# A change to a kernel

A Trainium2 kernel in Tile. Each change is traced through the code before it is run; then its result is given, and at the end why.

## The inputs

From the reference program:

~~~python
D_MODEL = 1024
BATCH = 1
SEQ = 1024
DEPTH = 1
GRID_W = 64
NA_HEAD_DIM = 64
NA_WIDTH = D_MODEL // 2
NA_HEADS = NA_WIDTH // NA_HEAD_DIM
NA_WIN_H = 8
NA_WIN_W = 16
GLA_HEADS = 4
GLA_KEY_WIDTH = D_MODEL // 4
GLA_VAL_WIDTH = D_MODEL // 2
GLA_DK = GLA_KEY_WIDTH // GLA_HEADS
GLA_DV = GLA_VAL_WIDTH // GLA_HEADS
GLA_GATE_RANK = 16
GLA_GATE_TAU = 16.0
GLA_CHUNK = 64
D_FF = 2816
ALPHA = (2 * DEPTH) ** 0.25
BETA = (8 * DEPTH) ** -0.25
LN_EPS = 1e-5
RMS_EPS = 1e-6
IN_SIZES = (NA_WIDTH, NA_WIDTH, NA_WIDTH,
            GLA_KEY_WIDTH, GLA_KEY_WIDTH,
            GLA_VAL_WIDTH, GLA_VAL_WIDTH,
            GLA_GATE_RANK, GLA_GATE_RANK,
            D_MODEL, D_MODEL)
N_IN = 3 * NA_WIDTH + 2 * GLA_KEY_WIDTH + 2 * GLA_VAL_WIDTH + 2 * GLA_GATE_RANK + 2 * D_MODEL
kernel_name = "hybrid_na_gla_macaron_deepnorm"
_drawn_inputs = setup_inputs
def setup_inputs(seed: int = 0) -> dict:
    key = jax.random.key(seed)
    ks = jax.random.split(key, 24)
    L, D, F = DEPTH, D_MODEL, D_FF
    nrm = lambda k, shape, scale: jax.random.normal(k, shape, jnp.float32) * scale
    col_scale = jnp.concatenate([jnp.full((sz,), BETA if i in (2, 5) else 1.0, jnp.float32)
                                 for i, sz in enumerate(IN_SIZES)])
    return {
        "x": nrm(ks[0], (BATCH, SEQ, D), 1.0),
        "ffn1_w_gate": nrm(ks[1], (L, D, F), D ** -0.5),
        "ffn1_w_up": nrm(ks[2], (L, D, F), D ** -0.5),
        "ffn1_w_down": nrm(ks[3], (L, F, D), BETA * F ** -0.5),
        "ln1_g": 1.0 + nrm(ks[4], (L, D), 0.02),
        "ln1_b": nrm(ks[5], (L, D), 0.02),
        "w_in": nrm(ks[6], (L, D, N_IN), D ** -0.5) * col_scale,
        "na_rpb": nrm(ks[7], (L, NA_HEADS, 2 * NA_WIN_H - 1, 2 * NA_WIN_W - 1), 0.02),
        "gla_w_dec2": nrm(ks[8], (L, 2, GLA_GATE_RANK, GLA_KEY_WIDTH), GLA_GATE_RANK ** -0.5),
        "gla_b_dec": nrm(ks[9], (L, 2, GLA_KEY_WIDTH), 0.01),
        "gla_norm_g": 1.0 + nrm(ks[10], (L, GLA_DV), 0.02),
        "w_branch_na": nrm(ks[11], (L, NA_WIDTH, D), NA_WIDTH ** -0.5),
        "w_branch_gla": nrm(ks[12], (L, GLA_VAL_WIDTH, D), GLA_VAL_WIDTH ** -0.5),
        "w_out": nrm(ks[13], (L, D, D), BETA * D ** -0.5),
        "ln2_g": 1.0 + nrm(ks[14], (L, D), 0.02),
        "ln2_b": nrm(ks[15], (L, D), 0.02),
        "ffn2_w_gate": nrm(ks[16], (L, D, F), D ** -0.5),
        "ffn2_w_up": nrm(ks[17], (L, D, F), D ** -0.5),
        "ffn2_w_down": nrm(ks[18], (L, F, D), BETA * F ** -0.5),
        "ln3_g": 1.0 + nrm(ks[19], (L, D), 0.02),
        "ln3_b": nrm(ks[20], (L, D), 0.02),
    }
def setup_inputs(seed=0):
    import zlib
    import numpy as np
    out = dict(_drawn_inputs(seed))
    spreads = {}
    factors = {'ln1_g': 2.734,
     'na_rpb': 200.0,
     'gla_w_dec2': 3.431,
     'gla_b_dec': 50.86,
     'gla_norm_g': 21.801,
     'ln2_g': 2.842,
     'ln2_b': 2.844,
     'ln3_g': 22.753,
     'ln3_b': 23.683,
     'ln1_b': 3.271}
    for name, (base, spread) in spreads.items():
        noise = np.random.default_rng([zlib.crc32(name.encode()), seed]).standard_normal(out[name].shape)
        drawn = base * np.exp(spread * noise) if base else spread * noise
        out[name] = __import__('jax').numpy.asarray(drawn.astype(out[name].dtype))
    for name, factor in factors.items():
        out[name] = (out[name] * factor).astype(out[name].dtype)
    return out
~~~

## The kernel

This version passes the check below. Parts that the changes do not touch are left out, as marked.

~~~python
from contextlib import ExitStack
import numpy as np
import concourse.bass as bass
import concourse.tile as tile
from concourse import mybir
from concourse._compat import with_exitstack
F32 = mybir.dt.float32
F32R = mybir.dt.float32r
BF16 = mybir.dt.bfloat16
U32 = mybir.dt.uint32
AF = mybir.ActivationFunctionType
ALU = mybir.AluOpType
AX = mybir.AxisListType
PSUM = bass.MemoryType.PSUM
DRAM = bass.MemoryType.DRAM
P = 128
D = 1024
S = 1024
KD = D // P
HF = 512
FT = 22
BLOCKS = ((0, 6), (6, 6), (12, 6), (18, 4))
ALPHA = float(np.float32(2.0 ** 0.25))
LN_EPS = 1e-5
RMS_EPS = 1e-6
NEG = -1.0e30
HOIST = 100
WARM = 15
GLA_D0 = 6.0
GLA_T0 = 23.7
GLA_DT = 31.1
GLA_OUT = (21.4, 30.7, 30.7, 42.7)
NA_T0 = 3.3
FIRST = (1, 2, 4, 8)
STEP = 0.65
LAGS_A = (5.0, 9.5, 8.0, 2.0)
LAGS_B = (2.6, 5.5, 4.7, 1.3)
LAGS_3A = (5.0, 8.0, 9.2, 1.7)
LAGS_3B = (5.0, 7.0, 5.7, 0.2)
GAP_3A = 2.0
GAP_3B = 0.5
LAGS_2A = (7.3, 8.4, 5.6, 2.0)
LAGS_2B = (2.7, 6.1, 3.9, 1.0)
LN_POOL = (1, 2, 3, 5)
COL0 = (0, 8, 24, 40)
COLW = (24, 32, 32, 24)
BOFF = (0, 288, 288, 672)
NBIAS = 960
@with_exitstack
def hybrid_layer(ctx, tc, xT, wg1, wu1, wd1, wg2, wu2, wd2, wcol, wnv, wgv, wdl, wgate,
                 wbr, wout, lnp, bias, dec2, bdec, ng, ident_d, masks_d, ln3, outT, outN):
    nc = tc.nc
    ln_lags = {(0, 0): (LAGS_A, 2.0), (0, 1): (LAGS_B, 0.0),
               (2, 0): (LAGS_3A, GAP_3A), (2, 1): (LAGS_3B, GAP_3B)}
    def pool(stack, name, bufs=1, space=None):
        kw = dict(name=name, bufs=bufs)
        if space is not None:
            kw["space"] = space
        if space is not DRAM:
            kw["reuse_waits"] = "tile"
        return stack.enter_context(tc.tile_pool(**kw))
    cpool = pool(ctx, "cpool")
    xpool = pool(ctx, "xpool", 32)
    apool = pool(ctx, "apool", 16)
    wpool = pool(ctx, "wpool", 4)
    lp = pool(ctx, "lp")
    dense = pool(ctx, "dense", 4, PSUM)
    aux = pool(ctx, "aux", 1, PSUM)
    PE = mybir.EngineType.PE
    dram = pool(ctx, "dram", 1, DRAM)
    uid = [0]
    def nm(s):
        uid[0] += 1
        return f"{s}_{uid[0]}"
    def const(shape, dt, src, name):
        t = cpool.tile(shape, dt, tag=name, name=name)
        nc.sync.dma_start(t, src)
        return t
    def load_w(src, n, resident=False, ahead=HOIST):
        raw = wpool.tile([P, n], F32, tag="raw", name=nm("raw"), bufs=2)
        if resident:
            wh, wl = xpool.tile([P, n], F32R, tag="x", name=nm("wh")), \
                xpool.tile([P, n], F32R, tag="x", name=nm("wl"))
        else:
            wh = wpool.tile([P, n], F32R, tag="wh", name=nm("wh"))
            wl = wpool.tile([P, n], F32R, tag="wl", name=nm("wl"))
        with tc.high_priority(offset=ahead):
            nc.sync.dma_start(raw, src)
            nc.scalar.activation(wh, raw, AF.Copy)
            nc.vector.tensor_tensor(wl, raw, wh.bitcast(F32), ALU.subtract)
        return wh, wl
    def mm_steps(ps, w, rhs):
        wh, wl = w
        m = ps.shape[0]
        n = len(rhs)
        for k in range(n):
            xh, xl = rhs[k]
            a = wh[:, k * m:(k + 1) * m]
            nc.tensor.matmul(ps, a, xh, start=k == 0, stop=False)
            nc.tensor.matmul(ps, a, xl, start=False, stop=False)
            nc.tensor.matmul(ps, wl[:, k * m:(k + 1) * m], xh, start=False, stop=k == n - 1)
            yield STEP * ps.shape[-1] / HF
    def dps(shape=(P, HF)):
        return dense.tile(list(shape), F32, tag="d", name=nm("d"))
    def split(src, hi, lo):
        nc.scalar.activation(hi, src, AF.Copy)
        nc.vector.tensor_tensor(lo, src, hi.bitcast(F32), ALU.subtract)
    def xtile(s):
        return xpool.tile([P, HF], F32R, tag="x", name=nm(s))
    def atile(dt=F32):
        return apool.tile([P, HF], dt, tag="a", name=nm("a"))
    x = [[None, None] for _ in range(KD)]
    xr = [[None, None] for _ in range(KD)]
    def load_x(k, h):
        raw = atile()
        nc.sync.dma_start(raw, xT[k, :, h * HF:(h + 1) * HF])
        hi, lo = xtile("xh"), xtile("xl")
        split(raw, hi, lo)
        x[k][h] = (hi, lo)
        xr[k][h] = raw
    wz = cpool.tile([P, HF], BF16, tag="wz", name="wz")
    nc.vector.memset(wz, 1.0)
    pz = aux.tile([P, HF], F32, tag="o", name="pz", bufs=1)
    for _ in range(WARM):
        nc.tensor.matmul(pz, wz[:, :P], wz, start=True, stop=True)
    raw = wpool.tile([P, D], F32, tag="raw", name=nm("raw"), bufs=2)
    first = [wpool.tile([P, D], F32R, tag=t, name=nm(t)) for t in ("wh", "wl")]
    c0 = 0
    for c1 in FIRST:
        w = slice(c0 * P, c1 * P)
        nc.sync.dma_start(raw[:, w], wg1[0, :, w])
        split(raw[:, w], first[0][:, w], first[1][:, w])
        for k in range(c0, c1):
            load_x(k, 0)
        c0 = c1
    first = (tuple(first), load_w(wu1[0], D, ahead=0))
    for k in range(KD):
        load_x(k, 1)
    ident = const([P, P], F32, ident_d, "ident")
    lnt = const([P, 48], F32, lnp, "lnp")
    ones = cpool.tile([P, P], F32, tag="ones", name="ones")
    nc.gpsimd.memset(ones, 1.0)
    ones_r = cpool.tile([P, P], F32R, tag="ones_r", name="ones_r")
# ... lines 144 to 146 left out
    def at(delay, fn):
        uid[0] += 1
        pending.append((clock[0] + delay, uid[0], fn))
        pending.sort(key=lambda e: e[:2])
    def run(*streams):
        for st_ in streams:
            for cost in st_:
                clock[0] += cost
                while pending and pending[0][0] <= clock[0]:
                    pending.pop(0)[2]()
    def flush():
        while pending:
            clock[0] = max(clock[0], pending[0][0])
            pending.pop(0)[2]()
    def hoist():
        return tc.high_priority(offset=HOIST)
    class Norm:
        def __init__(self, n, idx, eps, sums, tmp, sink, lags, gap=0.0):
            self.z, self.n, self.g0, self.eps = [], n, idx * 16, eps
            self.sums, self.tmp_, self.sink, self.lags, self.gap = sums, tmp, sink, lags, gap
            self.pc = None
            self.done = 0
        def tmp(self, dt=F32):
            return self.tmp_(dt)[:, :self.n]
        def pst(self, tag, bufs=1):
            return aux.tile([P, HF], F32, tag=tag, name=nm("pl"), bufs=bufs)[:, :self.n]
        def add(self, z):
            self.z.append(z)
            d = len(self.z) - 1
            if d == 0:
                self.s = self.sums()[:, :self.n]
                self.q = self.sums()[:, :self.n]
            elif d == 1:
                nc.vector.tensor_tensor(self.s, self.z[0], z, ALU.add)
            elif d < 4:
                nc.vector.tensor_tensor(self.s, self.s, z, ALU.add)
                if d == 3:
                    self.sr = self.tmp(F32R)
                    nc.scalar.activation(self.sr, self.s, AF.Copy)
                    at(self.lags[0], self.shift)
            if self.pc is not None:
                self.centre()
        def shift(self):
            self.pc = self.pst("o")
            nc.tensor.matmul(self.pc, ones_r, self.sr, start=True, stop=True)
            nc.vector.scalar_tensor_tensor(self.s, self.pc, -4.0 / 512, self.s, ALU.mult, ALU.add)
            self.centre()
        def centre(self):
            while self.done < len(self.z):
                d, z = self.done, self.z[self.done]
                nc.vector.scalar_tensor_tensor(z, self.pc, -1.0 / 512, z, ALU.mult, ALU.add)
                if d == 0:
                    nc.scalar.activation(self.q, z, AF.Square)
                else:
                    sq = self.tmp()
                    nc.scalar.activation(sq, z, AF.Square)
                    (nc.gpsimd if d in LN_POOL else nc.vector).tensor_tensor(
                        self.q, self.q, sq, ALU.add)
                if d > 3:
                    nc.vector.tensor_tensor(self.s, self.s, z, ALU.add)
                self.done += 1
            if self.done == KD:
                at(self.lags[1], self.stats)
        def stats(self):
            with hoist():
                self.stats_()
        def stats_(self):
            nt4 = self.n // P
            sm = lp.tile([P, 8, 4], F32, tag="ln_sm", name=nm("ln_sm"), bufs=1)
            dl, ve, sd, r0, t1, r, ex, dl2 = (sm[:, i, :nt4] for i in range(8))
            for src, dst, tag in ((self.s, dl, "pt"), (self.q, ex, "o")):
                st = self.pst(tag)
                for t in range(nt4):
                    nc.tensor.transpose(st[:, t * P:(t + 1) * P], src[:, t * P:(t + 1) * P],
                                        ident)
                nc.vector.tensor_reduce(dst, st.rearrange("p (t e) -> p t e", e=P), axis=AX.X,
                                        op=ALU.add)
                if dst is dl:
                    nc.vector.tensor_scalar(dl2, dl, 2.0 / D, None, ALU.mult)
                    nc.vector.tensor_scalar(dl, dl, 1.0 / D, None, ALU.mult)
                    nc.vector.tensor_tensor(t1, dl, dl, ALU.mult)
                    nc.vector.tensor_scalar(t1, t1, -1.0, self.eps, ALU.mult, ALU.add)
            nc.vector.scalar_tensor_tensor(ve, ex, 1.0 / D, t1, ALU.mult, ALU.add)
            nc.scalar.activation(sd, ve, AF.Sqrt)
            nc.vector.reciprocal(r0, sd)
            nc.vector.tensor_tensor(r0, r0, ve, ALU.mult)
            nc.vector.tensor_tensor(sd, sd, r0, ALU.add)
            nc.vector.reciprocal(r, sd)
            self.dg = []
            for eng, v in ((nc.vector, None), (nc.gpsimd, dl2)):
                dg = self.sums()[:, :self.n]
                for t in range(nt4):
                    eng.tensor_scalar(dg[:, t * P:(t + 1) * P], ident, r[:, t:t + 1],
                                      2.0 if v is None else v[:, t:t + 1], ALU.mult, ALU.mult)
                self.dg.append(dg)
            at(self.lags[2], self.scale)
        def spread(self, i):
            n = self.n
            if n == HF:
                ps = self.pst("s", 2)
            elif i == 0:
                self.both = aux.tile([P, HF], F32, tag="s", name=nm("pl"), bufs=2)
                ps = self.both[:, :n]
            else:
                ps = self.both[:, n:2 * n]
            nc.tensor.matmul(ps, ones, self.dg[i], start=True, stop=True)
            if i == 0:
                self.pr = [ps]
            else:
                self.pr.append(ps)
        def scale(self):
            self.spread(0)
            at(self.lags[3], self.scale2)
        def scale2(self):
            self.spread(1)
            for d in range(KD):
                if self.gap:
                    at(d * self.gap, lambda d=d: self.apply(d))
                else:
                    self.apply(d)
        def apply(self, d):
            z, g = self.z[d], self.g0 + d
            nc.vector.tensor_tensor(z, z, self.pr[0], ALU.mult)
            nc.vector.tensor_tensor(z, z, self.pr[1], ALU.subtract)
            nc.scalar.activation(z, z, AF.Identity, scale=lnt[:, g:g + 1],
                                 bias=lnt[:, g + 8:g + 9])
            self.sink(d, z)
    class TokenNorm:
        def __init__(self, eps, tmp, alloc, gb):
            self.z, self.eps, self.tmp_, self.gb = [], eps, tmp, gb
            self.w = [alloc() for _ in range(4)]
            sm = lp.tile([P, 8, 4], F32, tag="ln_sm", name=nm("ln_sm"), bufs=1)
            (self.s0, self.q0, self.s1, self.q1, self.nc, self.mean, self.e, self.ve, self.sd,
             self.r0, self.r, self.dl) = (sm[:, i // 2, 2 * (i % 2):2 * (i % 2) + 2]
                                         for i in range(12))
        def add(self, z):
            self.z.append(z)
            if len(self.z) == KD - 2:
                self.part(0, [aux.tile([P, HF], F32, tag=t, name=nm("tz"), bufs=1)
                              for t in ("pt", "o")])
            elif len(self.z) == KD:
                with hoist():
                    self.finish()
        def part(self, i, ps):
            for d in range(4):
                for t in range(2):
                    nc.tensor.transpose(ps[t][:, d * P:(d + 1) * P],
                                        self.z[4 * i + d][:, t * P:(t + 1) * P], ident)
            s, q = ((self.s0, self.q0), (self.s1, self.q1))[i]
# ... lines 296 to 302 left out
            if i == 0:
                self.ps = [ps]
                nc.vector.tensor_scalar(self.e, q, 0.25 / D, self.eps / 4, ALU.mult, ALU.add)
            else:
                self.ps.append(ps)
        def finish(self):
            self.part(1, [dps() for _ in range(2)])
            V, dl, e = nc.vector, self.dl, self.e
            V.tensor_tensor(self.mean, self.s0, self.s1, ALU.add)
            V.tensor_scalar(self.mean, self.mean, 1.0 / D, None, ALU.mult)
            V.tensor_tensor(dl, self.s1, self.s0, ALU.subtract)
            V.scalar_tensor_tensor(dl, dl, -0.25 / D / D, dl, ALU.mult, ALU.mult)
            V.tensor_tensor(e, e, dl, ALU.add)
            V.scalar_tensor_tensor(self.ve, self.q1, 0.25 / D, e, ALU.mult, ALU.add)
            nc.scalar.activation(self.sd, self.ve, AF.Sqrt)
            V.reciprocal(self.r0, self.sd)
            V.tensor_tensor(self.r0, self.r0, self.ve, ALU.mult)
            V.tensor_tensor(self.sd, self.sd, self.r0, ALU.add)
            V.reciprocal(self.r, self.sd)
        def apply(self):
            for i in range(4):
                t, c = i % 2, i // 2
                nc.vector.scalar_tensor_tensor(self.w[i], self.ps[c][t], self.mean[:, t:t + 1],
                                               self.gb[c], ALU.subtract, ALU.mult)
            for i in range(4):
                t, c = i % 2, i // 2
                w = self.w[i]
                if i == 1:
                    nc.scalar.activation(w, w, AF.Copy, scale=self.r[:, t:t + 1])
                    nc.gpsimd.tensor_tensor(w, w, self.gb[2 + c], ALU.add)
                else:
                    nc.vector.scalar_tensor_tensor(w, w, self.r[:, t:t + 1], self.gb[2 + c],
                                                   ALU.mult, ALU.add)
                nc.sync.dma_start(outN[t * P:(t + 1) * P, c * HF:(c + 1) * HF], w)
    def to_x(xn, h):
        def sink(d, y):
            hi, lo = xtile("xh"), xtile("xl")
            nc.scalar.activation(hi, y, AF.Copy)
            nc.gpsimd.tensor_tensor(lo, y, hi.bitcast(F32), ALU.subtract)
            xn[d][h] = (hi, lo)
        return sink
    def tagged(pl, tags, bufs):
        c = [0]
        def alloc(dt=F32):
            c[0] += 1
            t = tags[c[0] % len(tags)]
            return pl.tile([P, HF], dt, tag=t, name=nm(t), bufs=bufs)
        return alloc
    def stage():
        return lp.tile([P, HF], F32, tag="sl", name=nm("sl"), bufs=2)
    class Ffn:
        def __init__(self, stack, x, xr, hs, wg, wu, wd, idx):
            self.x, self.xr, self.hs, self.wg, self.wu, self.wd = x, xr, hs, wg, wu, wd
            self.idx = idx
            self.hp = pool(stack, "hp", 14)
            self.T = [[None] * 4 for _ in range(4)]
            self.acc = [[None, None] for _ in range(KD)]
            self.ht = [[None, None] for _ in range(FT)]
            self.sums = tagged(self.hp, ("hh", "hl"), 14)
            self.tmp = tagged(self.hp, ("hr",), 7)
        def sr(self):
            return self.hp.tile([P, HF], F32, tag="sr", name=nm("sr"), bufs=4)
        def hpair(self):
            return (self.hp.tile([P, HF], F32R, tag="hh", name=nm("hh")),
                    self.hp.tile([P, HF], F32R, tag="hl", name=nm("hl")))
        def sums_of(self, i):
            b11, b12 = self.xr[i]
            b21, b22 = self.xr[i + 4]
            t1, t2, t3, t4 = (self.sr() for _ in range(4))
            outs = [self.hpair(), self.hpair()]
            nc.vector.tensor_tensor(t1, b12, b11, ALU.subtract)
            split(t1, *outs[0])
            nc.vector.tensor_tensor(t2, b22, t1, ALU.subtract)
            split(t2, *outs[1])
            nc.vector.tensor_tensor(t3, b22, b12, ALU.subtract)
            nc.vector.tensor_tensor(t4, b21, t2, ALU.subtract)
            outs += [(atile(F32R), atile(F32R)) for _ in range(2)]
            split(t3, *outs[2])
            split(t4, *outs[3])
            for n in range(4):
                self.T[n][i] = outs[n]
        def glu(self, f, ws, h, c0=0, cn=HF, spill=False):
            cs = slice(c0, c0 + cn)
            rhs = [(a[:, cs], b[:, cs]) for a, b in (self.x[k][h] for k in range(KD))]
            pg = dps()[:, :cn]
            yield from mm_steps(pg, ws[0], rhs)
            pu = dps()[:, :cn]
            yield from mm_steps(pu, ws[1], rhs)
            with hoist():
                sl = stage()[:, :cn]
                nc.scalar.activation(sl, pg, AF.Silu)
                hr = self.tmp()[:, :cn]
                nc.vector.tensor_tensor(hr, pu, sl, ALU.mult)
            if spill:
                nc.sync.dma_start(self.hs[f, :, h * HF:(h + 1) * HF], hr)
                return
            if c0 == 0:
                self.ht[f][h] = self.hpair()
            hi, lo = self.ht[f][h]
            split(hr, hi[:, cs], lo[:, cs])
        def gate_up(self, f):
            return load_w(self.wg[f], D), load_w(self.wu[f], D)
        def factors(self, f):
            rg = wpool.tile([P, D], F32, tag="raw", name=nm("raw"), bufs=2)
            ru = wpool.tile([P, D], F32, tag="raw", name=nm("raw"), bufs=2)
            c = wpool.tile([P, D], F32R, tag="wh", name=nm("wh")), \
                wpool.tile([P, D], F32R, tag="wl", name=nm("wl"))
            e = wpool.tile([P, D], F32R, tag="wh", name=nm("wh")), \
                wpool.tile([P, D], F32R, tag="wl", name=nm("wl"))
            lo, hi = slice(0, HF), slice(HF, D)
            with tc.high_priority(offset=HOIST):
                nc.sync.dma_start(rg, self.wg[f])
                nc.sync.dma_start(ru, self.wu[f])
                split(rg, *c)
                s1, s2, s3, s4 = (self.sr() for _ in range(4))
                p1, p2, p4 = (self.hpair() for _ in range(3))
                nc.vector.tensor_tensor(s1, ru[:, lo], ru[:, hi], ALU.add)
                split(s1, *p1)
                nc.vector.tensor_tensor(s2, s1, rg[:, lo], ALU.subtract)
                split(s2, *p2)
                split(ru[:, hi], *(t[:, lo] for t in e))
                nc.vector.tensor_tensor(s4, rg[:, hi], s2, ALU.subtract)
                split(s4, *p4)
                nc.vector.tensor_tensor(s3, rg[:, lo], ru[:, lo], ALU.subtract)
                split(s3, *(t[:, hi] for t in e))
            part = lambda w, sl_: tuple(t[:, sl_] for t in w)
            return dict(a11=part(c, lo), a12=part(c, hi), a22=part(e, lo), s3=part(e, hi),
                        s1=p1, s2=p2, s4=p4)
        def product(self, ps, w, rhs, first=False):
            wh, wl = w
            for k in range(4):
                xh, xl = rhs[k]
                a = wh[:, k * P:(k + 1) * P]
                sg = dict(skip_group_check=not first)
                nc.tensor.matmul(ps, a, xh, start=first and k == 0, stop=False, **sg)
                nc.tensor.matmul(ps, a, xl, start=False, stop=False, **sg)
                nc.tensor.matmul(ps, wl[:, k * P:(k + 1) * P], xh, start=False, stop=k == 3,
                                 **sg)
                yield STEP
        def blocks(self, fs):
            x, T = self.x, self.T
            b11, b21, b22 = ([x[k + o][h] for k in range(4)]
                             for o, h in ((0, 0), (4, 0), (4, 1)))
            prev = None
            for f in [*fs, None]:
                if f is not None:
                    w = self.factors(f)
                    X = dps()
                    yield from self.product(X, w["a11"], b11, True)
                    s1 = self.tmp()
                    with hoist():
                        nc.scalar.activation(s1, X, AF.Copy)
                    Y = dps()
                    yield from self.product(Y, w["a12"], b21, True)
                    with hoist():
                        nc.vector.tensor_tensor(s1, Y, s1, ALU.add)
                        nc.scalar.activation(s1, s1, AF.Silu)
                if prev:
                    g, pX, p1, p2, p5, pw = prev
                    yield from self.product(pX, pw["s3"], T[2])
                    with hoist():
                        nc.vector.tensor_tensor(p5, pX, p5, ALU.add)
                        nc.vector.tensor_tensor(p2, p2, p5, ALU.mult)
                    nc.sync.dma_start(self.hs[g, :, HF:], p2)
                if f is not None:
                    Z = dps()
                    yield from self.product(Z, w["s1"], T[0], True)
                    s5 = self.tmp()
                    with hoist():
                        nc.scalar.activation(s5, Z, AF.Copy)
                    yield from self.product(X, w["s2"], T[1])
                    s2 = self.tmp()
                    with hoist():
                        nc.scalar.activation(s2, X, AF.Copy)
                if prev:
                    yield from self.product(pX, pw["a22"], T[3])
                    with hoist():
                        nc.vector.tensor_tensor(p1, pX, p1, ALU.mult)
                    nc.sync.dma_start(self.hs[g, :, :HF], p1)
                if f is not None:
                    yield from self.product(Z, w["s4"], b22)
                    with hoist():
                        nc.vector.tensor_tensor(s2, Z, s2, ALU.add)
                        nc.scalar.activation(s2, s2, AF.Silu)
                    prev = f, X, s1, s2, s5, w
        def down(self, b, d, w, h, c0=0, cn=HF):
            f0, n = BLOCKS[b]
            ps = dps()[:, :cn]
            yield from mm_steps(ps, w, [(a[:, c0:c0 + cn], b[:, c0:c0 + cn]) for a, b in
                                        (self.ht[f][h] for f in range(f0, f0 + n))])
            x = self.x
            with hoist():
                if b == 0:
                    a = self.acc[d][h] = atile()
                    nc.vector.scalar_tensor_tensor(a, x[d][h][0].bitcast(F32), 2 * ALPHA, ps,
                                                   ALU.mult, ALU.add)
                    nc.vector.scalar_tensor_tensor(a, x[d][h][1].bitcast(F32), 2 * ALPHA, a,
                                                   ALU.mult, ALU.add)
                else:
                    a = self.acc[d][h][:, c0:c0 + cn]
                    nc.vector.tensor_tensor(a, a, ps, ALU.add)
        def fetch(self, f, halves=(0, 1)):
            for h in halves:
                raw = self.tmp()
                self.ht[f][h] = self.hpair()
                with tc.high_priority(offset=HOIST):
                    nc.sync.dma_start(raw, self.hs[f, :, h * HF:(h + 1) * HF])
                    split(raw, *self.ht[f][h])
        def down_block(self, b):
            f0, n = BLOCKS[b]
            for hs in ((0,), (1,)) if b == 0 else ((0, 1),):
                for f in range(f0, f0 + n):
                    self.fetch(f, hs)
            step = 2 if b == 0 else 1
            for d in range(0, KD, step):
                ws = [load_w(self.wd[e, :, f0 * P:(f0 + n) * P], n * P)
                      for e in range(d, d + step)]
                for h in range(2):
                    for e, w in enumerate(ws):
                        run(self.down(b, d + e, w, h))
        def go(self, first, parts, sink_of):
            head = 2
            w2 = []
            for f in (0, 1):
                ws = first if f == 0 and first else self.gate_up(f)
                run(self.glu(f, ws, 0, spill=True))
                w2.append(ws)
            for f in (0, 1):
                run(self.glu(f, w2[f], 1, spill=True))
            for i in range(4):
                self.sums_of(i)
            last = len(BLOCKS) - 1
            f0, n = BLOCKS[last]
            run(self.blocks(range(head, f0 + 1)))
            for b in range(last):
                self.down_block(b)
            self.fetch(f0)
            for f in range(f0 + 1, f0 + n):
                run(self.glu(f, self.gate_up(f), 0))
            run(self.glu(f0 + 1, self.gate_up(f0 + 1), 1))
            wr = [load_w(self.wd[d, :, f0 * P:(f0 + n) * P], n * P, True) for d in range(KD)]
            ws = {}
            idx, acc, tmp, sums = self.idx, self.acc, self.tmp, self.sums
            for h, c0, cn in parts:
                if h == 1:
                    for f in range(f0 + 2, f0 + n):
                        ws[f] = self.gate_up(f) if c0 == 0 else ws[f]
                        run(self.glu(f, ws[f], 1, c0, cn))
                if c0:
                    ln = TokenNorm(4 * LN_EPS, tmp, sums, gb)
                    nc.scalar.activation(ln.sd[:, 0:1], ones[:, 0:1], AF.Sqrt)
                    for d in range(KD):
                        run(self.down(last, d, wr[d], h, c0, cn))
                        ln.add(acc[d][h][:, c0:c0 + cn])
                    ln.apply()
                    continue
                if cn < HF:
                    gb = [sums() for _ in range(4)]
                    for i, t in enumerate(gb):
                        nc.sync.dma_start(t, ln3[0:1, i * HF:(i + 1) * HF]
                                          .to_broadcast([P, HF]))
                lags, gap = ln_lags[idx, h]
                ln = Norm(cn, idx, 4 * LN_EPS, sums, tmp, sink_of(h, c0, cn), lags, gap)
                for d in range(KD):
                    run(self.down(last, d, wr[d], h, c0, cn))
                    ln.add(acc[d][h][:, c0:c0 + cn])
    region = tc.manual_schedule(engines={PE})
    region.__enter__()
    x1 = [[None, None] for _ in range(KD)]
    ffn1 = ExitStack()
    hid = dram.tile([FT, P, S], F32, tag="hid", name="hid")
    Ffn(ffn1, x, xr, hid, wg1, wu1, wd1, 0).go(first, ((0, 0, HF), (1, 0, HF)),
                                              lambda h, c0, cn: to_x(x1, h))
    vscr = dram.tile([S, HF], F32, tag="vscr", name="vscr")
    gqk = dram.tile([4, P, S], F32, tag="gqk", name="gqk")
    gv = dram.tile([8, P, HF], F32, tag="gv", name="gv")
    gos = dram.tile([4, P, S], F32, tag="gos", name="gos")
    m1s = dram.tile([KD, P, S], F32, tag="m1s", name="m1s")
    dls = dram.tile([32, S], F32, tag="dls", name="dls")
    def tok_major(w_d, dst):
        wq = [load_w(w_d[i], 1024) for i in range(4)]
        for t in range(8):
            h, c = t // 4, (t % 4) * P
            ps = dps()
            for k in range(KD):
                xh, xl = x1[k][h]
                wh, wl = wq[k // 2]
                o = (k % 2) * HF
                a, b = xh[:, c:c + P], xl[:, c:c + P]
                nc.tensor.matmul(ps, a, wh[:, o:o + HF], start=k == 0, stop=False)
                nc.tensor.matmul(ps, a, wl[:, o:o + HF], start=False, stop=False)
                nc.tensor.matmul(ps, b, wh[:, o:o + HF], start=False, stop=k == KD - 1)
                yield STEP
            sb = stage()
            nc.scalar.activation(sb, ps, AF.Copy)
            nc.sync.dma_start(dst(t), sb)
    def spill(src, m, dst, scale=1.0):
        w = load_w(src, KD * m)
        for h in range(2):
            ps = dps((m, HF))
            yield from mm_steps(ps, w, x1h[h])
            sb = stage()
            nc.scalar.activation(sb[:m], ps, AF.Copy, scale=scale)
            nc.sync.dma_start(dst[:, h * HF:(h + 1) * HF], sb[:m])
    run(tok_major(wnv, lambda t: vscr[t * P:(t + 1) * P, :]))
    assert not pending
    ffn1.close()
    x1h = [[x1[k][h] for k in range(KD)] for h in range(2)]
    def decay_rank():
        raw = wpool.tile([P, KD, 32], F32, tag="raw", name=nm("raw"), bufs=2)
        nc.sync.dma_start(raw, wdl)
        w = wpool.tile([P, KD, 64], F32R, tag="wh", name=nm("wh"))
        nc.scalar.activation(w[:, :, 0:32], raw, AF.Copy)
        nc.vector.tensor_tensor(w[:, :, 32:64], raw, w[:, :, 0:32].bitcast(F32), ALU.subtract)
        for h in range(2):
            ps = dps((64, HF))
            for k in range(KD):
                xh, xl = x1[k][h]
                if k:
                    nc.tensor.matmul(ps[0:32], w[:, k - 1, 0:32], x1[k - 1][h][1], start=False,
                                     stop=False)
                if k == KD - 1:
                    nc.tensor.matmul(ps[0:32], w[:, k, 0:32], xl, start=False, stop=False)
                nc.tensor.matmul(ps, w[:, k], xh, start=k == 0, stop=k == KD - 1)
                yield STEP * 2 / 3
            sb = stage()
            nc.scalar.activation(sb[0:32], ps[32:64], AF.Copy)
# ... lines 630 to 634 left out
    o_na = [[None, None] for _ in range(4)]
    blk = lambda t: t.rearrange("p (r b c) -> p b r c", r=8, b=4)
    unblk = lambda t: t.rearrange("p (b r c) -> p r b c", r=8, b=4)
    grid = lambda t: t.rearrange("p (r c) -> p r c", c=64)
    pair = {}
    def qk_pair(p):
        wq = load_w(wcol[p], D)
        wk = load_w(wcol[4 + p], D)
        k2 = [npool.tile([P, S], F32R, tag="k2", name=nm("k2"), bufs=4) for _ in range(2)]
        kl = npool.tile([P, S], F32R, tag="kl", name=nm("kl"), bufs=2)
        vp = npool.tile([P, 16, P], F32, tag="vp", name=nm("vp"), bufs=2)
# ... lines 646 to 652 left out
        for h in range(2):
            hs = slice(h * HF, (h + 1) * HF)
            pq = dps()
            yield from mm_steps(pq, wq, [(blk(hi), blk(lo)) for hi, lo in x1h[h]])
            sides = []
            for hh in range(2):
                a, o = slice(64 * hh, 64 * hh + 64), slice(64 - 64 * hh, 128 - 64 * hh)
                t = npool.tile([P, HF], F32R, tag="q2", name=nm("q2"), bufs=4)
# ... lines 661 to 673 left out
    def na_idx(i):
        return i // 16, (i // 8) % 2, i % 2, (i // 2) % 4
    def na_scores(i):
        p, rb, hh, b = na_idx(i)
        q2, k2, kl, vp = pair[p]
        w, c0 = COLW[b], COL0[b]
        nk = 12 * w
        if hh == 0 and b != 2:
            bt = npool.tile([P, 2, 384], F32, tag="bt", name=nm("bt"), bufs=2)
# ... lines 683 to 689 left out
        s = aux.tile([P, 384], F32, tag="s", name=nm("s"), bufs=2)
# ... lines 691 to 694 left out
        e = npool.tile([P, 384], F32, tag="e", name=nm("e"), bufs=3)
        sm = npool.tile([P, 4], F32, tag="sm", name=nm("sm"), bufs=4)
# ... lines 697 to 703 left out
    def na_transpose(i):
        w = COLW[(i // 2) % 4]
        e = na_e.pop(i)
        pt = aux.tile([P, 384], F32, tag="pt", name=nm("pt"), bufs=1)
        for g in range(3):
            nc.tensor.transpose(pt[:4 * w, g * P:(g + 1) * P], e[:, 4 * w * g:4 * w * (g + 1)],
                                ident)
        et = npool.tile([P, 384], F32, tag="et", name=nm("et"), bufs=3)
        nc.scalar.activation(et[:4 * w], pt[:4 * w], AF.Copy)
        na_t[i] = et
    def na_values(i):
        if i % 2 == 0:
            return
        p, rb, hh, b = na_idx(i)
        vp = pair[p][3]
        if i % 8 == 1:
            na_o[0] = aux.tile([P, HF], F32, tag="o", name=nm("po"), bufs=1)
# ... lines 721 to 732 left out
    def na_events(s0, s1, t0, t1):
        u = (t1 - t0) / (s1 - s0)
        for s in range(s0, s1):
            t = t0 + (s - s0) * u
            if s >= 3:
                at(t, lambda i=s - 3: na_values(i))
            if 2 <= s < 66:
                at(t, lambda i=s - 2: na_transpose(i))
            if s < 64:
                at(t, lambda i=s: na_scores(i))
# ... lines 743 to 756 left out
    dec2r = gp.tile([96, 4, P], F32, tag="sq", name="dec2r")
    nc.sync.dma_start(dec2r, dec2)
    dec2t = gp.tile([96, 4, P], F32R, tag="dec2", name="dec2t")
    nc.scalar.activation(dec2t, dec2r, AF.Copy)
    nc.vector.tensor_tensor(dec2t[64:96], dec2r[64:96], dec2t[64:96].bitcast(F32), ALU.subtract)
    bdect = gp.tile([P, 4], F32, tag="bdec", name="bdect")
    nc.sync.dma_start(bdect, bdec)
    ngt = gp.tile([P, 1], F32, tag="ng", name="ngt")
    nc.sync.dma_start(ngt, ng)
    masks = gp.tile([P, 2, P], U32, tag="masks", name="masks")
    nc.sync.dma_start(masks, masks_d)
    rmask = gp.tile([P, S], F32, tag="rmask", name="rmask")
    nc.gpsimd.memset(rmask, 1.0)
    nc.gpsimd.memset(rmask.rearrange("p (n c) -> p n c", c=64)[:, :, 0:1], 0.0)
    az = [gp.tile([P, HF], F32, tag=f"az{i}", name=f"az{i}") for i in range(2)]
    for t in az:
        nc.gpsimd.memset(t, 0.0)
    dlT = gp.tile([96, S], F32R, tag="dlT", name="dlT")
    for h, tag in enumerate(("on", "gst")):
        hs = slice(h * HF, (h + 1) * HF)
        dlr = gp.tile([32, HF], F32, tag=tag, name=nm("dlr"))
# ... lines 778 to 783 left out
    def t4(tag):
        return gp.tile([P, S], F32, tag=tag, name=nm(tag))
    def gla_decay(hd):
        H = heads[hd]
# ... lines 788 to 792 left out
        v = gp.tile([P, 8, P], F32, tag="gvt", name=nm("gvt"))
        nc.sync.dma_start(v, gv[:, :, hd * P:(hd + 1) * P].rearrange("t p e -> p t e"))
        z, nl = t4("gz"), t4("gn")
        for h in range(2):
            hs = slice(h * HF, (h + 1) * HF)
            ps = aux.tile([P, HF], F32, tag="s", name=nm("zs"), bufs=2)
# ... lines 799 to 807 left out
        bl = gp.tile([P, 16], F32, tag="bl", name=nm("bl"))
        nc.vector.tensor_copy(bl[0:64], ch(nl)[0:64, :, 63])
        nc.vector.tensor_copy(bl[64:128], ch(nl)[64:128, :, 0])
        dec = gp.tile([P, 16], F32, tag="dec", name=nm("dec"))
# ... lines 812 to 821 left out
        ket = gp.tile([P, 8, P], F32, tag="ket", name=nm("ket"))
        st = gp.tile([P, 16, P], F32, tag="st", name=nm("st"))
# ... lines 824 to 826 left out
    def gla_ktrans(hd, h):
        H = heads[hd]
        ps = aux.tile([P, HF], F32, tag="pt", name=nm("kps"), bufs=1)
        for t in range(4):
            nc.tensor.transpose(ps[:, t * P:(t + 1) * P],
                                H["z"][:, (4 * h + t) * P:(4 * h + t + 1) * P], ident)
        nc.scalar.activation(H["ket"][:, 4 * h:4 * h + 4],
                             ps.rearrange("p (t e) -> p t e", e=P), AF.Copy)
    def gla_state(hd, j, c):
        H = heads[hd]
        st, dec, a = H["st"], H["dec"], slice(64 * c, 64 * c + 64)
        ps = aux.tile([P, 4, P], F32, tag="s", name=nm("sadd"), bufs=2)
# ... lines 839 to 854 left out
    def gla_attn(hd, h, i):
        H = heads[hd]
        a = slice(64 * i, 64 * i + 64)
        ps = aux.tile([P, HF], F32, tag="s", name=nm("att"), bufs=2)
        for t in range(4):
            ts = slice((4 * h + t) * P, (4 * h + t + 1) * P)
            nc.tensor.matmul(ps[:, t * P:(t + 1) * P], H["kt"][a, ts], H["qt"][a, ts],
                             start=True, stop=True)
        nc.vector.copy_predicated(az[h].rearrange("p (t c) -> p t c", c=P),
                                  masks[:, i:i + 1].to_broadcast([P, 4, P]),
                                  ps.rearrange("p (t c) -> p t c", c=P))
    def gla_out(hd, h):
        H = heads[hd]
        po = aux.tile([P, HF], F32, tag="o", name=nm("go"), bufs=1)
# ... lines 869 to 878 left out
    def gla_rms(hd, po):
        sq = gp.tile([P, HF], F32, tag="sq", name=nm("sq"))
        nc.scalar.activation(sq, po, AF.Square)
        ss = gp.tile([P, 4, 4], F32, tag="ss", name=nm("ss"), bufs=2)
# ... lines 883 to 891 left out
        on = gp.tile([P, 4, P], F32, tag="on", name=nm("on"))
# ... lines 893 to 895 left out
    def gla_otrans(hd, h):
        on = heads[hd]["on"]
        pt = aux.tile([P, HF], F32, tag="pt", name=nm("opt"), bufs=1)
        for t in range(4):
            nc.tensor.transpose(pt[:, t * P:(t + 1) * P], on[:, t], ident)
        sb = gp.tile([P, HF], F32, tag="gst", name=nm("gst"))
        nc.scalar.activation(sb, pt, AF.Copy, scale=ngt[:, 0:1])
        nc.sync.dma_start(gos[hd, :, h * HF:(h + 1) * HF], sb)
    def gate_na(j):
        wga = load_w(wgate[j], D)
        wb = load_w(wbr[0, j], HF)
        for h in range(2):
            pg = dps()
            yield from mm_steps(pg, wga, x1h[h])
            sb = lp.tile([P, HF], F32, tag="hr", name=nm("m1"), bufs=1)
            nc.scalar.activation(sb, pg, AF.Sigmoid)
            py = dps()
            yield from mm_steps(py, wb, [o_na[k][h] for k in range(4)])
            nc.vector.tensor_tensor(sb, sb, py, ALU.mult)
            nc.sync.dma_start(m1s[j, :, h * HF:(h + 1) * HF], sb)
    og = [[None, None] for _ in range(4)]
    def out_gate(i):
        w = load_w(wcol[12 + i], D)
        for h in range(2):
            ps = dps()
            yield from mm_steps(ps, w, x1h[h])
            og_in = lp.tile([P, HF], F32, tag="hr", name=nm("ld"), bufs=1)
# ... lines 923 to 932 left out
        add = lambda t, f, *a: at(b + t, lambda: f(*a))
# ... lines 934 to 950 left out
    def merge(j):
        wga = load_w(wgate[KD + j], D)
        wb = load_w(wbr[1, j], HF)
        for h in range(2):
            m1 = lp.tile([P, HF], F32, tag="hr", name=nm("ld"), bufs=1)
# ... lines 956 to 964 left out
            hi = mp.tile([P, HF], F32R, tag="mh", name=nm("mh"))
            lo = mp.tile([P, HF], F32R, tag="ml", name=nm("ml"))
            split(sb, hi, lo)
            mg[j][h] = (hi, lo)
    def project(d, h, sink):
        w = load_w(wout[d], D)
        ps = dps()
        yield from mm_steps(ps, w, [mg[k][h] for k in range(KD)])
        a = atile()
        with hoist():
            nc.vector.scalar_tensor_tensor(a, x1[d][h][0].bitcast(F32), ALPHA, ps, ALU.mult,
                                           ALU.add)
        nc.vector.scalar_tensor_tensor(a, x1[d][h][1].bitcast(F32), ALPHA, a, ALU.mult, ALU.add)
        sink.add(a)
# ... lines 979 to 982 left out
    sums, tmp = tagged(lp, ("sl",), 2), tagged(lp, ("hr",), 1)
    second = []
    def to_x2(h):
        put = to_x(x2, h)
        def sink(d, y):
            put(d, y)
            x2r[d][h] = y
        return sink
    for h in range(2):
        ln = Norm(HF, 1, LN_EPS, sums, tmp, to_x2(h), LAGS_2B if h else LAGS_2A,
                  0.0 if h else 2.0)
        for d in range(KD):
            run(project(d, h, ln))
    mrg.close()
    def to_out(h, c0, cn):
        def sink(d, y):
            nc.sync.dma_start(outT[d, :, h * HF + c0:h * HF + c0 + cn], y)
        return sink
# ... lines 1001 to 1005 left out
def _cols(w, k=8):
    n = w.shape[1] // P
    return np.ascontiguousarray(w.reshape(k, P, n, P).transpose(2, 1, 0, 3)).reshape(n, P, k * P)
def _moving(w):
    return np.ascontiguousarray(w.reshape(4, 2, P, HF).transpose(0, 2, 1, 3)).reshape(4, P, 2 * HF)
# ... lines 1011 to 1064 left out
    same = (s // 64) == (c // 64)
    ins["masks_d"] = np.stack([same & (s <= c), same & (s > c)], axis=1).astype(np.uint32)
    return ins
def kernel(**inputs):
# ... lines 1069 to 1073 left out
    for name, a in _layout(inputs).items():
        arrays[f"in_{name}"] = a
        args[name] = nc.dram_tensor(f"in_{name}", a.shape, mybir.dt.from_np(a.dtype),
                                    kind="ExternalInput").ap()
    n = HF // 2
    out = [nc.dram_tensor(name, shape, F32, kind="ExternalOutput").ap()
# ... lines 1080 to 1086 left out
~~~

## The check

Each version is built for the chip and then run in the instruction-level simulator with its race detector on. The run must end, and the outputs must be finite and agree with the reference within bounds. A version can fail by a data race, a semaphore race, a deadlock, NaN or inf, wrong values, a read of memory that it has not written, or a refusal by the build. The simulator fills memory that was never written with NaN and refuses most reads of bytes that still belong to an earlier tile. Tile gives a tile its slot at its first write; tiles of one tag take their slots in the order in which the code first writes them, while other ready work may be reordered; a deadlock over slots is found when the kernel is built.

## Change 1, to the kernel above

~~~diff
--- before.py
+++ after.py
@@ -19,7 +19,8 @@
 KD = D // P
 HF = 512
 FT = 22
-BLOCKS = ((0, 6), (6, 6), (12, 6), (18, 4))
+BLOCKS = ((0, 6), (6, 6))
+LAST = ((12, 6), (18, 4))
 ALPHA = float(np.float32(2.0 ** 0.25))
 LN_EPS = 1e-5
 RMS_EPS = 1e-6
@@ -358,7 +359,6 @@
             self.T = [[None] * 4 for _ in range(4)]
             self.acc = [[None, None] for _ in range(KD)]
             self.ht = [[None, None] for _ in range(FT)]
-            self.sums = tagged(self.hp, ("hh", "hl"), 14)
             self.tmp = tagged(self.hp, ("hr",), 7)
         def sr(self):
             return self.hp.tile([P, HF], F32, tag="sr", name=nm("sr"), bufs=4)
@@ -501,6 +501,21 @@
                 else:
                     a = self.acc[d][h][:, c0:c0 + cn]
                     nc.vector.tensor_tensor(a, a, ps, ALU.add)
+        def finish(self, d, ws, h, c0, cn):
+            cs = slice(c0, c0 + cn)
+            ps = dps()[:, :cn]
+            todo = [(w, i, f0 + i) for w, (f0, n) in zip(ws, LAST) for i in range(n)]
+            for j, ((wh, wl), i, f) in enumerate(todo):
+                hi, lo = self.ht[f][h]
+                a = wh[:, i * P:(i + 1) * P]
+                nc.tensor.matmul(ps, a, hi[:, cs], start=j == 0, stop=False)
+                nc.tensor.matmul(ps, a, lo[:, cs], start=False, stop=False)
+                nc.tensor.matmul(ps, wl[:, i * P:(i + 1) * P], hi[:, cs], start=False,
+                                 stop=j == len(todo) - 1)
+                yield STEP * cn / HF
+            a = self.acc[d][h][:, cs]
+            with hoist():
+                nc.vector.tensor_tensor(a, a, ps, ALU.add)
         def fetch(self, f, halves=(0, 1)):
             for h in halves:
                 raw = self.tmp()
@@ -531,41 +546,37 @@
                 run(self.glu(f, w2[f], 1, spill=True))
             for i in range(4):
                 self.sums_of(i)
-            last = len(BLOCKS) - 1
-            f0, n = BLOCKS[last]
-            run(self.blocks(range(head, f0 + 1)))
-            for b in range(last):
+            run(self.blocks(range(head, FT)))
+            for b in range(len(BLOCKS)):
                 self.down_block(b)
-            self.fetch(f0)
-            for f in range(f0 + 1, f0 + n):
-                run(self.glu(f, self.gate_up(f), 0))
-            run(self.glu(f0 + 1, self.gate_up(f0 + 1), 1))
-            wr = [load_w(self.wd[d, :, f0 * P:(f0 + n) * P], n * P, True) for d in range(KD)]
-            ws = {}
-            idx, acc, tmp, sums = self.idx, self.acc, self.tmp, self.sums
+            (f2, n2), (f3, n3) = LAST
+            wr = [None] * KD
+            idx, acc, tmp = self.idx, self.acc, self.tmp
+            sums = tagged(self.hp, ("sr",), 4)
+            dead = lambda dt=F32: xpool.tile([P, HF], dt, tag="x", name=nm("dead"))
             for h, c0, cn in parts:
-                if h == 1:
-                    for f in range(f0 + 2, f0 + n):
-                        ws[f] = self.gate_up(f) if c0 == 0 else ws[f]
-                        run(self.glu(f, ws[f], 1, c0, cn))
+                if c0 == 0:
+                    for f in range(f2, f3 + n3):
+                        self.fetch(f, (h,))
                 if c0:
-                    ln = TokenNorm(4 * LN_EPS, tmp, sums, gb)
+                    ln = TokenNorm(4 * LN_EPS, tmp, dead, gb)
                     nc.scalar.activation(ln.sd[:, 0:1], ones[:, 0:1], AF.Sqrt)
-                    for d in range(KD):
-                        run(self.down(last, d, wr[d], h, c0, cn))
-                        ln.add(acc[d][h][:, c0:c0 + cn])
-                    ln.apply()
-                    continue
-                if cn < HF:
-                    gb = [sums() for _ in range(4)]
+                else:
+                    lags, gap = ln_lags[idx, h]
+                    ln = Norm(cn, idx, 4 * LN_EPS, sums, tmp, sink_of(h, c0, cn), lags, gap)
+                if c0 == 0 and cn < HF:
+                    gb = [dead() for _ in range(4)]
                     for i, t in enumerate(gb):
                         nc.sync.dma_start(t, ln3[0:1, i * HF:(i + 1) * HF]
                                           .to_broadcast([P, HF]))
-                lags, gap = ln_lags[idx, h]
-                ln = Norm(cn, idx, 4 * LN_EPS, sums, tmp, sink_of(h, c0, cn), lags, gap)
                 for d in range(KD):
-                    run(self.down(last, d, wr[d], h, c0, cn))
+                    w = load_w(self.wd[d, :, f2 * P:(f2 + n2) * P], n2 * P)
+                    if wr[d] is None:
+                        wr[d] = load_w(self.wd[d, :, f3 * P:(f3 + n3) * P], n3 * P, True)
+                    run(self.finish(d, (w, wr[d]), h, c0, cn))
                     ln.add(acc[d][h][:, c0:c0 + cn])
+                if c0:
+                    ln.apply()
     region = tc.manual_schedule(engines={PE})
     region.__enter__()
     x1 = [[None, None] for _ in range(KD)]
~~~

### Trace

1. The diff, hunk by hunk.
 - `BLOCKS` keeps (0,6),(6,6). `LAST` takes (12,6),(18,4).
 - `self.sums` (tags hh/hl, 14) is removed from `Ffn`.
 - `finish` is new: one `dps()` bank, 10 hidden tiles, 30 matmuls, then an add into `acc`.
 - `go`: `blocks` now runs over 2..21, and the `glu` runs of the tail are gone. `sums` becomes tag `sr` (4), `dead` takes xpool tag `x`, and the tail fetches 10 tiles per half. `w` is loaded per d in each part, and `wr` is filled in the first part. The TokenNorm is built before its products, and its four work tiles come from `dead`.

2. `blocks(range(head, FT))`: does every row fetched later exist? Rows 0 and 1 come from `glu(..., spill=True)`. Rows 2..21 are stored by `hs[g, :, HF:]` and `hs[g, :, :HF]`. The trailing `None` trip drains f=21. `hid` is [22,128,1024], so all rows are written before `fetch`. Each f takes three `hpair`s. T[0] and T[1] hold 8, and 8+6=14 still lets two f's be live. This closes.

3. `finish` indices. `todo` is (w,0,12)..(w,5,17),(wr,0,18)..(wr,3,21). The first trip j=0 has `start=True`. Middle trip j=6 reads wr columns 0:128 against `ht[18]`. The last trip j=9 reads wr columns 384:512, and its third matmul has `stop=True`. The resident tile is 4*128=512 wide and the streamed one is 768. The comprehension binds its own `f0`. The bank holds one group at a time, with `start` first. Operands are F32R in SBUF and output is in PSUM, and the add has one PSUM input on VectorE. This closes.

4. Tag `x`, 32 slots, FFN1. The last reads of `x` are in `blocks` and in `down` with b==0, both before the tail. `wr` takes 16, and the part 0 sinks take 16 (x1 half 0). The part 1 sinks need 16 more, and these come from `wr`, whose last read is `finish(7)` of part 1. `stats` follows that read, so the order holds. For FFN2: wr 16, gb 4, TokenNorm w 4, total 24. This closes.

5. Tag hh/hl, 14 slots. Part 0 fetches 10. Part 1 fetches 10 more, of which the last six wait for releases of `ht[f][0]`. Those reads are PE work of part 0, traced earlier, and they depend on nothing from the later fetches. Raws on `hr` (7) turn over the same way. No cycle.

6. Tag `sr`, 4 slots: is it enough for two overlapping norms? One part costs 8*10*0.65=52. Part 0 takes s0 and q0. Its `stats` comes 9.5 (idx 0) or 8.0 (idx 2) into the next part and writes two `dg`. With full-width parts, the next s is first written at add d=1 (13.0) and takes s0's slot, already read by the stats transposes. In a 256-wide part each d costs 3.25, so s1 is first written at 6.5, before the part 0 stats at 8.0. Then the order is s0,q0,s1,dg,dg: the first dg takes the fourth slot and the second waits for s0 or q0. The transposes of both `self.s` and `self.q` precede the dg writes and do not need them, so that also closes. q1 is first written after `shift`, at 13+5=18, when s0 and q0 are both released and the second dg has taken only one of their two slots.

7. PSUM tags in the last Ffn, in clock units from the start of the 256-wide first part. Part 0 stats (pt, o) come at 8.0, shift of part 1 (o) at 18.0, and the part ends at 26.0. Its last `add` calls `centre`, since `pc` is set, giving done==8 and `at(7.0, stats)`, that is 33.0. TokenNorm's `part(0)` takes pt and o at 26+19.5=45.5, after that. Banks alone give no cycle.

8. Next, the small tile `ln_sm`. Both classes call `lp.tile([P, 8, 4], F32, tag="ln_sm", ..., bufs=1)`: Norm inside `stats_`, TokenNorm in its constructor. Which is written first now? The removed code ran `glu` for f=20 and 21 with `c0, cn` before `ln = TokenNorm(...)`. Each was 2*8*0.325=5.2, so 10.4 units passed, and the pending stats at +7.0 fired inside them. The new tail has `if c0 == 0:` around the fetches and no `run` between the last `finish` of the previous part and `TokenNorm(...)`. The clock stays at 26.0, with stats pending for 33.0.

9. Following it: `nc.scalar.activation(ln.sd[:, 0:1], ones[:, 0:1], AF.Sqrt)` writes TokenNorm's ln_sm at clock 26.0 and takes the only slot. The slot was last used by part 0's stats, so this write can go. That tile stays live through `part`, `finish` and `apply` (`self.mean`, `self.r`). At 33.0, inside `run(self.finish(2, ...))` of the third part, `stats_` creates the Norm's ln_sm. Its first write is the `tensor_reduce` into `dl`, which must wait for TokenNorm's release.

10. Can TokenNorm finish without that Norm? PE is under `tc.manual_schedule(engines={PE})`, so its order is the traced one. After the stats transposes comes `scale` at 33+5.7=38.7, whose `nc.tensor.matmul(ps, ones, self.dg[i], ...)` needs `dg`. That needs `r`, hence the Norm's ln_sm. TokenNorm's own transposes are traced at 45.5, behind that matmul. So the Norm's ln_sm waits for TokenNorm's reads, those wait for PE transposes, and these wait behind the spread matmul, which waits for the Norm's ln_sm. High priority on `stats` does not change the order of first writes in a tag. The cycle is closed.

11. Is a part with c0 non-zero really run? The call of the last `go` is left out. What is printed points one way: `to_out(h, c0, cn)`, `outN`, `n = HF // 2` before the outputs, the branch `cn < HF` that fills `gb`, and the entry `(2, 1)` of `ln_lags`. FFN1 has only full-width parts and does not meet the cycle.

12. Remaining places. `gb` is bound in the narrow first part and used in the next, as needed. `dead` tiles are written by DMA for gb. TokenNorm's w are first written either in `part`, partly left out, or by `apply`. Nothing there fails on the printed lines, and pool sizes barely move.

13. Forecast: numerics, slots of `x`, `hh` and `sr`, and PSUM all hold. The single `ln_sm` slot is claimed by TokenNorm's warm-up Sqrt before the previous Norm's statistics are traced. This forms a wait cycle through the fixed PE order on every schedule, and it should be found when the kernel is built.

Verdict before the run: it deadlocks (chance of passing: 5 in 100).

### Result

The version deadlocked.

~~~text
DeadlockException: Deadlock detected!
Tile ln_sm_3241_16493 (needed by I-16497, InstTensorReduce from kernel.py::223) is waiting for a slot of tag 'ln_sm' of pool 'lp' (bufs=1); all of that tag's slots are held by ln_sm_3228_16390.
If the tiles on a line above must be live at the same time, raise bufs= for their tag or give some of them another tag.
  line 1092, in kernel: with tile.TileContext(nc) as tc:
~~~

## Trying a fix

Steps 8 to 10 found it: `ln_sm_3228_16390` is TokenNorm's tile, written by the warm-up Sqrt, and `ln_sm_3241_16493` is the Norm's, wanted by I-16497. The warm-up needs only some destination: `ln.w[0]` costs no space, whereas a second `ln_sm` slot would.

~~~diff
--- before.py
+++ after.py
@@ -561,5 +561,5 @@
                 if c0:
                     ln = TokenNorm(4 * LN_EPS, tmp, dead, gb)
-                    nc.scalar.activation(ln.sd[:, 0:1], ones[:, 0:1], AF.Sqrt)
+                    nc.scalar.activation(ln.w[0][:, 0:1], ones[:, 0:1], AF.Sqrt)
                 else:
                     lags, gap = ln_lags[idx, h]
~~~

TokenNorm's `ln_sm` is now first written in `part(0)`, at 45.5, after the Norm's statistics at 33.0, whose last readers, the `dg` products, precede the spread matmuls. So the order is Norm, then TokenNorm, without a cycle. `w[0]` takes its `x` slot earlier, but 24 of 32 are used, and its later writes cover the warm-up value. What remains is a fault hidden behind the deadlock, such as one resting on the left-out lines of `part`. Chance of passing: 86 in 100.

The patched version passed the check.

The run confirms that the cycle is gone at build and that the outputs pass; the patched version was not run on a chip. It cures the fault. The Norm's statistics, due "at 33.0", are traced at 33.15, still before 45.5. As before the change, the tag has one slot, and TokenNorm's first write to its small tile waits for the Norm's release. That this first write falls in `part(0)` can be read from the printed lines: `part(0)` writes `self.e`, and after the patch nothing earlier writes that tile.

## Why change 1 failed

One slot goes to tiles of a tag in the order of their first writes in the code; the stated check gives that rule. The message shows only the slot half of the cycle, and the half through the fixed PE order follows from the code. Before the change, the `glu` runs for the narrow last part let the pending `stats` fire before TokenNorm's warm-up wrote its tile.

On a chip. The build stops while the instructions are being ordered, so no program exists and nothing reaches a chip.

The trace in hindsight. Steps 8 to 10 decided it.

Step 10 is false in one number: "33+5.7=38.7". The callback fires at the first clock value not below 33.0, which is 26+22*0.325=33.15, so `scale` is due at 38.85. That is still before 45.5, and the finding stands. The times 9.5, 8.0, 18.0 and 33.0 in steps 6, 7 and 9 are due times as well; those callbacks fire at the next clock value, and no order changes by it.

The patched version keeps the `sr`, `hh`/`hl` and PSUM arrangements, and in tag `x` it only makes the first write of `w[0]` earlier, so its passing bears out steps 4 to 7 for the check. Steps 9 to 12 leaned on a last `go` call with a c0 part, which is left out. The failure supports that inference.

To carry over. When work between two phases is removed or moved, recompute which delayed callbacks now fire after the next phase's first tile write. For each tag that both phases share and that has too few slots for both, check whether a fixed engine order or the slots of another tag close a cycle.
